# A change to a kernel

A Trainium2 kernel in raw Bass. Each change is traced through the code before it is run; then its result is given, and at the end why.

## The inputs

From the reference program:

~~~python
D_MODEL = 1024
BATCH = 1
SEQ = 256
DEPTH = 2
HEAD_DIM_ATTN = 64
N_HEADS_SB = 8
N_HEADS_DIL = 8
WIDTH_SB = N_HEADS_SB * HEAD_DIM_ATTN
WIDTH_DIL = N_HEADS_DIL * HEAD_DIM_ATTN
ATTN_WIDTH = WIDTH_SB + WIDTH_DIL
DIL_CONFIGS = ((128, 1), (512, 4), (2048, 16))
Q_BLOCK = 128
NUM_BUCKETS = 32
MAX_DISTANCE = 2048
N_HEADS_MLSTM = 8
HEAD_DIM_MLSTM = D_MODEL // N_HEADS_MLSTM
MLSTM_WIDTH = N_HEADS_MLSTM * HEAD_DIM_MLSTM
MLSTM_CHUNK = 128
CONV_WIDTH = 4
FORGET_BIAS_LO = 3.0
FORGET_BIAS_HI = 6.0
D_FF = 2816
N_EVEN = (DEPTH + 1) // 2
N_ODD = DEPTH // 2
EPS = 1e-6
N_EVEN_2 = (DEPTH + 1) // 2
N_ODD_2 = DEPTH // 2
HEAD_DIM = 64
NEG = -1e30
BIG = 1e30
NORM_EPS = 1e-6
N_BUCKETS = 32
MAX_DISTANCE_2 = 1024
N_BIAS_HEADS = 8
NSA_HEADS = 8
NSA_KV_HEADS = 2
NSA_GROUP = NSA_HEADS // NSA_KV_HEADS
CMP_LEN = 32
CMP_STRIDE = 16
CMP_HIDDEN = 256
SLC_BLOCK = 64
SLC_TOPN = 16
NSA_WINDOW = 512
NSA_QBLOCK = 128
MOBA_HEADS = 8
MOBA_BLOCK = 256
MOBA_TOPK = 3
MLA_HEADS = 4
def setup_inputs(seed=0):
    out = dict(first_inputs(seed))
    for name, value in second_inputs(seed + 1).items():
        if name != "x":
            out[name + "_2"] = value
    return out
def setup_inputs(seed=0):
    import zlib
    import numpy as np
    out = dict(_drawn_inputs(seed))
    spreads = {}
    factors = {'mlstm_head_g': 3.473,
     'rel_table_2': 3.129,
     'final_norm_2': 8.362,
     'norm_mix_2': 8.0,
     'norm_ffn_2': 3.498,
     'nsa_pos_k_2': 8.0,
     'nsa_pos_v_2': 8.0,
     'nsa_ck_w1_2': 4.53,
     'nsa_ck_w2_2': 5.074,
     'mla_q_norm_2': 8.0,
     'mla_kv_norm_2': 8.0,
     'mla_w_q_up_2': 3.111,
     'swa_sinks_2': 46.57}
    for name, (base, spread) in spreads.items():
        noise = np.random.default_rng([zlib.crc32(name.encode()), seed]).standard_normal(out[name].shape)
        drawn = base * np.exp(spread * noise) if base else spread * noise
        out[name] = jnp.asarray(drawn.astype(out[name].dtype))
    for name, factor in factors.items():
        out[name] = (out[name] * factor).astype(out[name].dtype)
    return out
~~~

## The kernel

This version passes the check below. Parts that the changes do not touch are left out, as marked.

~~~python
import math
from contextlib import ExitStack
import numpy as np
import concourse.bass as bass
from concourse import mybir
F32 = mybir.dt.float32
F32R = mybir.dt.float32r
ALU = mybir.AluOpType
ACT = mybir.ActivationFunctionType
AX = mybir.AxisListType
P = 128
T = 256
TT = T // P
D = 1024
KT = D // P
DH = 64
H = 8
# ... lines 18 to 20 left out
FE = 512
EC = FE // 256
W3 = 3 * P
NCMP = 15
NEG = -1e30
# ... lines 26 to 28 left out
GAINBUFS = 4
# ... lines 30 to 37 left out
    scaled = np.log(np.maximum(d, 1).astype(np.float32) / np.float32(16)) / np.float32(math.log(max_distance / 16))
    log_part = 16 + (scaled * np.float32(16)).astype(np.int32)
    return np.where(d < 16, d, np.minimum(log_part, 31))
C_IDENT = 0
# ... lines 42 to 50 left out
C_EPS = C_LOWER + 16
# ... lines 52 to 58 stand in the diff
    c[:, C_IDENT:C_IDENT + P] = np.eye(P)
    c[:, C_MSTRICT:C_MSTRICT + P] = (j > p)[:, :P]
    for at, mask in ((C_STICK, np.where(j > p, 0, NEG)), (C_MINCL, j >= p)):
# ... lines 62 to 67 left out
    inv = np.float32(10000.0) ** (-np.arange(0, 64, 2, dtype=np.float32) / np.float32(64))
# ... lines 69 to 71 left out
    a = np.arange(4)
# ... lines 73 to 78 stand in the diff
    count = (d <= 128) * 1 + (d % 4 == 0) * 1 + (d % 16 == 0) * 1
# ... lines 80 to 83 left out
    rows = np.zeros((32, 5, W3), np.float32)
# ... lines 85 to 92 left out
def spread(ap, axis, n):
    dims = [list(x) for x in ap.ap]
    return bass.AP(ap.tensor, ap.offset, dims[:axis] + [[0, n]] + dims[axis:])
def build(nc, I, out):
    ctx = ExitStack()
    with ctx:
        def sb(name, shape, dt=F32):
# ... lines 100 to 109 left out
        nrm = sb("nrm", [P, TT, D])
        xh = sb("xh", [P, KT, T], F32R)
        xl = sb("xl", [P, KT, T], F32R)
        const = sb("const", [P, NCONST])
# ... lines 114 to 116 left out
        biasT = sb("biasT", [P, H, W3])
        big_addr = -(-nc.sbuf_base // 32) * 32
        big = sb("big", [P, 8192])
# ... lines 120 to 126 left out
        small = sb("small", [P, 512])
        aux = sb("aux", [P, 1664])
# ... lines 129 to 132 left out
        psum = ctx.enter_context(nc.psum_tensor("psum", [P, 8, 512], F32))
# ... lines 134 to 144 left out
        piece_used = sem("piece_used")
        split = sem("piece_split")
        high = sem("high")
# ... lines 148 to 155 left out
        bias_in = sem("bias_in")
# ... lines 157 to 177 left out
        zeroed = sem("keys_padded")
# ... lines 179 to 182 left out
        scaled = sem("outputs_scaled")
# ... lines 184 to 192 left out
        comp_pe, comp_act, comp_dve = trio("compress")
        cmp_pe, cmp_act, cmp_dve = trio("cmp")
# ... lines 195 to 208 left out
        ident = const[:, C_IDENT:C_IDENT + P]
        def cols(w, c0, n):
            return w[:, c0:c0 + n].rearrange("(k p) n -> p k n", p=P)
        def slot(n, shape):
            k, w = shape
            return ring[n % RING][:, 0:k * w].rearrange("p (k w) -> p k w", k=k)
# ... lines 215 to 233 left out
        GU, DN, GUM = (KT, 256), (2, D), (KT // 2, FE)
# ... lines 235 to 263 left out
        wide_flat = wide[:, :, :, :].rearrange("p a h w -> p (a h w)")
# ... lines 265 to 267 left out
        S_NMX, S_SUM, S_INV = 88, 104, 120
        S_G = 136
        S_COL, S_THR, S_DEN = 184, 200, 216
        S_MG = 136
# ... lines 272 to 277 stand in the diff
        pad_b = [bias_flat[0:8, W3 + 512 * i:W3 + 512 * (i + 1)] for i in range(2)]
# ... lines 279 to 285 left out
        M_PRE, M_V = 0, 4096
# ... lines 287 to 293 stand in the diff
            return big[:, at:at + TT * w].rearrange("p (t w) -> p t w", t=TT)
        def big_t(at, m):
            return big[:, at + m * T:at + (m + 1) * T]
        def t2(at, scale=1.0):
            return [("TT", 0, 256, big[:, at:at + 512], scale)]
        def zpad(tile, pairs, scale=1.0):
            return ("Z", 0, pairs * P, tile, scale)
        def n1(dst, c=0, scale=1.0):
            return ("N", c, dst.shape[2], dst, scale)
# ... lines 303 to 309 left out
        def gview(at):
            return small[:, at:at + 48].rearrange("p (t w) -> p t w", t=TT)
        PROJ = {
# ... lines 313 to 321 left out
            "even": [qgroup(0, N_Q, 0.125), qgroup(1, N_Q, 0.125),
# ... lines 323 to 329 stand in the diff
            "odd": [[n1(big_n(O_CQ, 256))], [n1(big_n(O_CKV, P)), n1(big_n(O_KR, 64), P)],
# ... lines 331 to 333 left out
        PROJ_AT, at = {}, 0
# ... lines 335 to 343 left out
        def pair_heads(qat, keys):
            def products(p, t):
                q, n = big[:, qat + p * T + t * P:qat + p * T + (t + 1) * P], (t + 1) * P
                return [(0, 2 * n, q, padded(keys, p)[:, :, 0:n], True, True)]
            return products
# ... lines 349 to 353 left out
        def mla_heads(p, t):
            got, n = [], (t + 1) * P
            for i, h in enumerate(next_to(p)):
                qrT = aux[0:64, A_QRT + h * T + t * P:A_QRT + h * T + (t + 1) * P]
                got.append((i * n, i * n + n, big_t(O_QNT, h)[:, t * P:(t + 1) * P], big_t(O_KNT, h)[:, 0:n], True, False))
# ... lines 359 to 377 stand in the diff
                            lambda h, t: big_n(O_V, P)[:, t, 64 * (h // 4):64 * (h // 4) + 64],
                            H, 64, 512, pad=S_PAD + 32),
        }
        PADDED = [name for name in SOFT if SOFT[name]["pad"] is not None]
        at, steps = 0, 0
        for i, spec in enumerate(SOFT.values()):
# ... lines 384 to 389 stand in the diff
        stream = []
        def add(name, *args, gains=0, pieces=()):
            STAGES.append((name, args, gains))
            stream.extend(pieces)
# ... lines 394 to 420 left out
        for layer in range(2):
            add("norm", "ada", gains=3)
# ... lines 423 to 432 stand in the diff
                add("latent", pieces=[("one", cols(I["mla_w_q_up_2"][0], 0, 768), (2, 768)),
# ... lines 434 to 443 left out
        for name, _, _ in STAGES:
            INSTANCE.append(seen.get(name, 0))
            seen[name] = INSTANCE[-1] + 1
        GAINS = []
# ... lines 448 to 466 left out
        def boundary(eng, s):
# ... lines 468 to 473 stand in the diff
        @block.sync
        def _(sp):
            def load(n, src, shape):
                if n >= RING:
                    sp.wait_ge(piece_used, n - RING + 1)
                sp.dma_start(slot(n, shape), src).then_inc(loaded[n % RING], 16)
# ... lines 480 to 509 left out
        def _(pool):
# ... lines 511 to 577 left out
            for s, (name, args, used) in enumerate(STAGES):
                if name == "setup":
# ... lines 580 to 583 left out
                    for i in range(3):
                        pool.dma_start(rowbuf[i], spread(onerow[i], 1, P)).then_inc(rows_out, 16)
# ... lines 586 to 588 left out
                if name == "project":
                    for tile in {"attn": (big[:, QA:QA + 2048], big[:, KD:KD + 2048]),
# ... lines 591 to 596 stand in the diff
                    small_in(aux[0:64, 16:144], I["mlstm_conv_w"][0].rearrange("j (t p) -> (j t) p", p=P))
# ... lines 598 to 617 left out
                for _ in range(used):
                    if g < len(GAINS):
# ... lines 620 to 634 stand in the diff
        def early(s):
# ... lines 636 to 648 left out
                eng.wait_ge(tile_done, ran(s, "residual") + 1)
# ... lines 650 to 674 left out
        R_LOC, R_SLOTW, R_AFF = 800, 808, 900
# ... lines 676 to 689 left out
        hid = nrm[:, :, :].rearrange("p t (h w) -> p t h w", h=H)
# ... lines 691 to 698 stand in the diff
            def mm(out_, lhsT, rhs, start, stop, **kw):
                return pe.matmul(out_, lhsT, rhs, start=start, stop=stop, **kw)
            def piece_in(n):
                pe.wait_ge(loaded[n % RING], slot_count(n))
            def used(last, n):
                last.then_inc(piece_used, 1)
                pe.wait_ge(piece_used, n + 1)
                pe.nop().then_inc(split, 1)
# ... lines 707 to 827 left out
            def stick(s, k):
# ... lines 829 to 852 left out
                pe.wait_ge(zeroed, 4)
# ... lines 854 to 860 left out
            def soft_attention(s, k, names):
                run = pairs_of(names)
# ... lines 863 to 869 stand in the diff
                def scores_read(name, p):
                    pe.wait_ge(biased, SOFT[name]["step0"] + SOFT[name]["steps"] * p + 2)
# ... lines 872 to 881 left out
                def values(name, p, side):
# ... lines 883 to 885 left out
                    if p == 0 and side == 0:
                        pe.wait_ge(scaled, 2 * a["index"])
                    pt, c = PT[side], slice(h * a["dv"], (h + 1) * a["dv"])
# ... lines 889 to 903 stand in the diff
                pe.wait_ge(extra_in, EXTRA["mlstm"])
# ... lines 905 to 951 left out
            def residual(s, k, kind, coef):
                if k == 0:
# ... lines 954 to 1014 stand in the diff
# ... lines 1015 to 1091 left out
            def moe(s, k, layer):
# ... lines 1093 to 1209 left out
                give_back(3)
# ... lines 1211 to 1218 stand in the diff
                    fns[name](s, INSTANCE[s], *args)
                boundary(pe, s + 1)
        @block.scalar
        def _(act):
            steps = [0]
            def link(ins):
                steps[0] += 1
                ins.then_inc(act_step, 1)
                act.wait_ge(act_step, steps[0])
            def high_part(n, shape):
                act.wait_ge(loaded[n % RING], slot_count(n))
                if n >= PARTS:
                    act.wait_ge(piece_used, n - PARTS + 1)
                w = shape[0] * shape[1]
                act.activation(wh[n % PARTS][:, 0:w], ring[n % RING][:, 0:w], ACT.Copy).then_inc(high, 1)
# ... lines 1234 to 1346 left out
            def project(s, k, name):
                widths = WIDTHS[name]
                act.wait_ge(ada_out, 16 * {"attn": 3, "mlstm": 9}.get(name, 12))
                for j, pieces in enumerate(PROJ[name]):
# ... lines 1351 to 1354 left out
                    for kind, c, m, dst, scale in pieces:
# ... lines 1356 to 1365 left out
                        elif kind == "Z":
                            n = m // P
                            both_ = dst.rearrange("p (j h t) -> p j h t", j=n, h=2)
                            src = psum[:, b, at:at + n * T].rearrange("p (j t) -> p j t", j=n)
                            act.activation(both_[0:64, :, 0, :], src[0:64], ACT.Copy, scale=scale)
                            dst, src = both_[64:P, :, 1, :], src[64:P]
                            at += n * T
                        else:
                            dst = dst.rearrange("p (i o t) -> p i o t", i=2, o=2)
# ... lines 1375 to 1381 stand in the diff
                    high_part(PIECE0[s] + j, GU)
                early_highs(s)
            def residual(s, k, kind, coef):
# ... lines 1385 to 1410 left out
            def soft_attention(s, k, names):
                run = pairs_of(names)
                for i, (name, p) in enumerate(run):
# ... lines 1414 to 1421 left out
                    act.wait_ge(p_turned, 2 * j + 1)
# ... lines 1423 to 1428 stand in the diff
                    if i == len(run) - 2:
                        for j, shape in enumerate(early(s + 2)):
                            high_part(PIECE0[s] + j, shape)
            def gates(s, k):
                act.wait_ge(gates_dve, 2)
                link(act.activation(aux[0:8, A_L:A_L + T], aux[0:8, A_F:A_F + T], ACT.Abs))
                link(act.activation(aux[0:8, A_L:A_L + T], aux[0:8, A_L:A_L + T], ACT.Exp, scale=-1.0))
# ... lines 1436 to 1445 left out
            def mlstm(s, k):
                def outputs(h):
                    act.wait_ge(ml_pe, 3 * h + 5 if h < H - 1 else 3 * H)
                    act.activation(raw[:, :, h, :], psum[:, 4 + h % 2, 0:2 * VW].rearrange("p (t w) -> p t w", t=TT),
                                   ACT.Copy).then_inc(ml_act, 1)
                for h in range(H):
                    act.wait_ge(ml_dve, 4 * h + 2)
                    act.activation(mE[h % 2], mE[h % 2], ACT.Exp, scale=-1.0).then_inc(ml_act, 1)
                    if h >= 1:
                        outputs(h - 1)
                    if h == 3:
                        for j, shape in enumerate(early(s + 2)):
                            high_part(PIECE0[s] + j, shape)
# ... lines 1459 to 1475 stand in the diff
                                   accum_out=stat[:, t:t + 1])
# ... lines 1477 to 1482 left out
                act.wait_ge(piece_used, n + 1)
# ... lines 1484 to 1497 left out
            def router(s, k):
                for t in range(TT):
                    act.activation(rows_h[:, t, :], nrm[:, t, :], ACT.Copy).then_inc(rows_high, 1)
                act.wait_ge(route_pe, 3 * k + 1)
                act.activation(route[0:E, R_AFF:R_AFF + T], psum[0:E, 0, 0:T], ACT.Sigmoid).then_inc(route_act, 1)
                act.activation(stat[:, 7:8], const[:, C_EPS:C_EPS + 1], ACT.Silu)
            def final(s, k):
                norm(s, k, None)
# ... lines 1506 to 1513 stand in the diff
                    fns[name](s, INSTANCE[s], *args)
# ... lines 1515 to 1517 left out
            act.dma_start(out.rearrange("(t p) d -> p t d", p=P), nrm[:, :, :]).then_inc(out_done, 16)
            act.wait_ge(out_done, 16)
        @block.vector
        def _(dve):
            steps = [0]
            def link(ins):
                steps[0] += 1
                ins.then_inc(dve_step, 1)
                dve.wait_ge(dve_step, steps[0])
            def mark(ins, signal, value):
                ins.then_inc(signal, 1)
                dve.wait_ge(signal, value)
            def tt(out_, a, b, op):
                return dve.tensor_tensor(out_, a, b, op)
# ... lines 1532 to 1606 left out
            def low_part(s, n, shape):
                dve.wait_ge(high, SPLIT0[s] + n - PIECE0[s] + 1)
                w = shape[0] * shape[1]
                tt(low[n % RING][:, 0:w], ring[n % RING][:, 0:w], wh[n % PARTS][:, 0:w].bitcast(F32), ALU.subtract)\
                    .then_inc(split, 1)
# ... lines 1612 to 1772 left out
            def biased_scores(name, p):
                a = SOFT[name]
                if a["bias"] and p == 0:
                    dve.wait_ge(bias_in, {"dilated": 32, "sliding": 96}.get(name, 64))
                j, at = a["pair0"] + p, a["step0"] + a["steps"] * p
                ha, hb = a["pair"](p)
# ... lines 1779 to 1785 stand in the diff
                                             in0=psum[:, bank, 0:2 * (hi - lo)].rearrange("p (h w) -> p h w", h=2),
                                             scalar=a["scale"], in1=add, op0=ALU.mult, op1=ALU.add).then_inc(biased, 1)
# ... lines 1788 to 1799 left out
            def scaled_values(name):
# ... lines 1801 to 1805 left out
                if a["pad"] is not None:
                    total = small[:, a["pad"] + 16:a["pad"] + 32].rearrange("p (t h) -> p h t", t=TT)
                    dve.wait_ge(pad_act, PADDED.index(name) + 1)
# ... lines 1809 to 1814 left out
                for t in range(TT):
# ... lines 1816 to 1822 stand in the diff
                        link(tt(part, y, f, ALU.mult))
# ... lines 1824 to 1832 stand in the diff
                    if j:
                        dve.wait_ge(headout, 2 * j)
                    dve.tensor_copy(PT[1][:, :], psum[:, 3, 0:W3]).then_inc(p_read_dve, 1)
                    if i + 2 < len(run):
                        biased_scores(*run[i + 2])
                    if i == len(run) - 1:
                        for j, shape in enumerate(early(s + 2)):
# ... lines 1840 to 1845 stand in the diff
# ... lines 1846 to 1873 left out
            def mlstm(s, k):
# ... lines 1875 to 1907 left out
                dve.tensor_reduce(den[:, 1, :], sq[:, 1], AX.X, ALU.add).then_inc(ml_dve, 1)
# ... lines 1909 to 1912 left out
                for t in range(TT):
                    ins = tt(nrm[:, t, :], nrm[:, t, :], gain[g % GAINBUFS][:, :], ALU.mult)
                    if t == TT - 1:
                        mark(ins, gain_used, g + 1)
# ... lines 1917 to 1968 stand in the diff
                sin = const[:, C_SIN + 32 * t:C_SIN + 32 * t + 32]
# ... lines 1970 to 2081 left out
            def final(s, k):
# ... lines 2083 to 2090 stand in the diff
                if name in fns:
# ... lines 2092 to 2105 left out
    I = {name: nc.dram_tensor(f"in_{name}", a.shape, F32, kind="ExternalInput").ap() for name, a in arrays.items()}
# ... lines 2107 to 2110 left out
~~~

## The check

Each version is built for the chip and then run in the instruction-level simulator with its race detector on. The run must end, and the outputs must be finite and agree with the reference within bounds. A version can fail by a data race, a semaphore race, a deadlock, NaN or inf, wrong values, a read of memory that it has not written, or a refusal by the build. The simulator fills memory that was never written with NaN and refuses most reads of bytes that still belong to an earlier tile.

## Change 1, to the kernel above

~~~diff
--- before.py
+++ after.py
@@ -52,7 +52,8 @@
 C_FLIP = C_EPS + 1
 C_IOTA = C_FLIP + P
 C_EPS4 = C_IOTA + P
-NCONST = C_EPS4 + 1
+C_BLOCK = C_EPS4 + 1
+NCONST = C_BLOCK + H
 def shape_constants():
     c = np.zeros((P, NCONST), np.float32)
     p, j = np.arange(P)[:, None], np.arange(T)[None, :]
@@ -73,6 +74,7 @@
     c[:, C_LOWER:C_LOWER + 16] = (a[None, :] < a[:, None]).reshape(1, 16)
     c[:, C_EPS] = EPS
     c[:, C_EPS4] = 4 * EPS
+    c[:, C_BLOCK:C_BLOCK + H] = p // 16 == np.arange(H)[None, :]
     c[:, C_FLIP:C_FLIP + P] = np.eye(P)[::-1]
     c[:, C_IOTA:C_IOTA + P] = np.arange(P)[None, :]
     d = 255 - np.arange(W3)
@@ -272,6 +274,7 @@
         S_PAD = 440
         S_RW, S_R = 232, 360
         S_SOFT = (88, 232)
+        S_CMP = (280, 296, 312)
         R_DIL, R_REL, R_PAD, R_PADMASK, R_END = 0, W3, 5 * W3, 5 * W3 + 512, 5 * W3 + 1024
         bias_flat = biasT[:, :, :].rearrange("p h w -> p (h w)")
         PAD_AE = 4096
@@ -287,7 +290,7 @@
         N_Q, N_KC, N_VC, N_VS, N_VW, N_KS, N_KW, N_QB, N_VB = 0, 1024, 1280, 1536, 1792, 2048, 2560, 3072, 4096
         WIDE_K = 4096
         N_F = 5632
-        (N_POS, N_U, N_GT, N_KCMP, N_VCMP) = (6656, 6720, 7232, 7360, 7376)
+        N_POS, N_U, N_GT, N_KCMP, N_CS, N_CPT, N_GV = 6656, 6720, 7232, 7360, 7392, 7648, 7904
         (O_Q, O_K, O_V, O_CQ, O_CKV, O_KR, O_QM, O_KVM, O_QNT, O_KNT) = (
             0, 1024, 1280, 1536, 2048, 2304, 2432, 3968, 6016, 7040)
         def big_n(at, w):
@@ -323,7 +326,7 @@
                      [("T", 0, P, big_t(N_KC, 0), 1.0), ("T", P, P, big_t(N_VC, 0), 1.0)],
                      [zpad(big[:, N_KS:N_KS + 512], 1), n1(big_n(N_VS, P), P)],
                      [zpad(big[:, N_KW:N_KW + 512], 1), n1(big_n(N_VW, P), P)],
-                     [n1(gview(S_G))],
+                     [("N", 0, 24, gview(S_G), None)],
                      t2(N_QB, 0.125), t2(N_QB + 512, 0.125),
                      [zpad(wide_flat[:, WIDE_K:WIDE_K + 1024], 2)], [zpad(wide_flat[:, WIDE_K + 1024:WIDE_K + 2048], 2)],
                      n256(N_VB, 512, 0), n256(N_VB, 512, 1)],
@@ -359,19 +362,19 @@
                 got.append((i * n, i * n + n, qrT, aux[0:64, A_KRT:A_KRT + n], False, True))
             return got
         vmla = big_n(O_KVM, 1024).rearrange("p t (h w) -> p t h w", h=MH)
-        def soft(products, pair, v, heads, dv, dst, bias=True, scale=1.0, pad=None, gate=None):
+        def soft(products, pair, v, heads, dv, dst, bias=True, scale=1.0, pad=None, gate=None, added=False):
             return dict(products=products, pair=pair, v=v, heads=heads, pairs=heads // 2, dv=dv, dst=dst, bias=bias,
-                        scale=scale, pad=pad, gate=gate)
+                        scale=scale, pad=pad, gate=gate, added=added)
         SOFT = {
             "dilated": soft(pair_heads(QD, big[:, KD:KD + 2048]), next_to,
                             lambda h, t: big_n(VD, 512)[:, t, 64 * h:64 * h + 64], H, 64, 512),
+            "moba": soft(pair_heads(N_QB, wide_flat[:, WIDE_K:WIDE_K + 2048]), next_to,
+                         lambda h, t: big_n(N_VB, 512)[:, t, 64 * h:64 * h + 64], H, 64, 512),
             "selected": soft(group_heads(N_Q, big[:, N_KS:N_KS + 512]), across,
                              lambda h, t: big_n(N_VS, P)[:, t, 64 * (h // 4):64 * (h // 4) + 64], H, 64, 0, gate=1),
             "window": soft(group_heads(N_Q, big[:, N_KW:N_KW + 512]), across,
                            lambda h, t: big_n(N_VW, P)[:, t, 64 * (h // 4):64 * (h // 4) + 64],
-                           H, 64, 0, gate=2, pad=S_PAD),
-            "moba": soft(pair_heads(N_QB, wide_flat[:, WIDE_K:WIDE_K + 2048]), next_to,
-                         lambda h, t: big_n(N_VB, 512)[:, t, 64 * h:64 * h + 64], H, 64, 512),
+                           H, 64, 0, gate=2, pad=S_PAD, added=True),
             "mla": soft(mla_heads, next_to, lambda h, t: vmla[:, t, h, P:2 * P], MH, P, 0, bias=False,
                         scale=192.0 ** -0.5),
             "sliding": soft(group_heads(O_Q, wide_flat[:, WIDE_K:WIDE_K + 512]), across,
@@ -384,6 +387,9 @@
             spec["index"], spec["pair0"], spec["step0"], spec["steps"] = i, at, steps, 4 if spec["pad"] is None else 5
             spec["nmx"], spec["sum"], spec["inv"] = (S_SOFT[i % 2] + 16 * j for j in range(3))
             at, steps = at + spec["pairs"], steps + spec["pairs"] * spec["steps"]
+        EVEN_RUN = ("moba", "selected", "window")
+        def low_bank(name, j):
+            return 6 if name in EVEN_RUN else 6 + j % 2
         def pairs_of(names):
             return [(name, p) for name in names for p in range(SOFT[name]["pairs"])]
         STAGES = []
@@ -423,10 +429,9 @@
             add("turn")
             if layer == 0:
                 add("project", "even", pieces=linear_slots(I["ev_w_in_2"][0], EVEN_IN))
-                add("compress", pieces=[("one", w1[half * 1024:half * 1024 + 1024, :].rearrange("(k p) n -> p k n", p=P), GU)
-                                        for w1 in (I["nsa_ck_w1_2"][0], I["nsa_cv_w1_2"][0]) for half in range(2)])
-                add("cmp")
-                add("soft", ("selected", "window", "moba"))
+                add("soft", EVEN_RUN, pieces=[("one", w1[half * 1024:half * 1024 + 1024, :]
+                                               .rearrange("(k p) n -> p k n", p=P), GU)
+                                              for w1 in (I["nsa_ck_w1_2"][0], I["nsa_cv_w1_2"][0]) for half in range(2)])
                 mixer_end(I["ev_w_out_2"][0], ("residual", "gate", None))
             else:
                 add("project", "odd", pieces=linear_slots(I["od_w_in_2"][0], ODD_IN))
@@ -468,6 +473,7 @@
             if not JOINED[s]:
                 eng.drain().then_inc(crossed, 1)
                 eng.wait_ge(crossed, CROSSED[s])
+        ZEROED = {"dilated": 4, "moba": 10, "mla": 12}
         def ran(s, *names):
             return sum(n in names for n, _, _ in STAGES[:s])
         block = ctx.enter_context(nc.Block())
@@ -591,6 +597,10 @@
                                  "even": (big[:, N_KS:N_KS + 1024], wide_flat[:, WIDE_K:WIDE_K + 2048]),
                                  "odd": (wide_flat[:, WIDE_K:WIDE_K + 512],)}.get(args[0], ()):
                         pad_keys(tile)
+                    if args[0] == "even":
+                        pool.wait_ge(zeroed, ZEROED["moba"] - 2)
+                        pool.memset(big[:, N_KCMP:N_KCMP + 32], 0.0).then_inc(zeroed, 1)
+                        pool.memset(big[:, N_GV:N_GV + 256], 0.0).then_inc(zeroed, 1)
                 if name == "project" and args[0] == "mlstm":
                     small_in(aux[0:8, 0:1], I["mlstm_b_gates"][0, 0:8].rearrange("(p a) -> p a", a=1))
                     small_in(aux[0:8, 1:2], I["mlstm_b_gates"][0, 8:16].rearrange("(p a) -> p a", a=1))
@@ -620,15 +630,16 @@
                         load_gain(g)
                         g += 1
         PIECE0, n_piece, extra = [], 0, iter(())
-        SLOTS = {"outproj": 4, "compress": 4, "latent": 2}
+        def raw_pieces(name, args):
+            return 2 if name == "latent" else 4 if name == "soft" and args[0] == EVEN_RUN else 0
         SQ0, n_sq = [], 0
         for name, args, _ in STAGES:
             PIECE0.append(n_piece)
             SQ0.append(n_sq)
             n_piece += (3 * args[0] if name == "ffn" else 6 * E if name == "moe" else len(PROJ[args[0]]) if name == "project"
-                        else SLOTS.get(name, 0))
+                        else 4 if name == "outproj" else raw_pieces(name, args))
             n_sq += 2 if name in ("norm", "final") or (name == "residual" and args[0] == "norm") else 0
-        SPLIT0 = [PIECE0[s] - sum(SLOTS.get(n, 0) for n, _, _ in STAGES[:s] if n != "outproj")
+        SPLIT0 = [PIECE0[s] - sum(raw_pieces(n, a) for n, a, _ in STAGES[:s])
                   for s in range(len(STAGES))]
         SPREAD0 = [sum(a[0] in ("ada", "gate") for n, a, _ in STAGES[:s] if n in ("norm", "residual"))
                    for s in range(len(STAGES))]
@@ -691,8 +702,10 @@
         qm = big[:, O_QM:O_QM + 1536].rearrange("p (t h w) -> p t h w", t=TT, h=MH)
         blocksF = [big[:, N_F + 480 * i:N_F + 480 * (i + 1)].rearrange("p (j v n) -> p j v n", j=16, v=2)
                    for i in range(2)]
-        cS = wide_flat[:, 0:256].rearrange("p (h t n) -> p h t n", h=H, t=TT)
-        cPT = wide_flat[:, 1024:3072]
+        cS = big[:, N_CS:N_CS + 256].rearrange("p (t h n) -> p t h n", t=TT, h=H)
+        cPT = big[:, N_CPT:N_CPT + 256]
+        kcmp = big[:, N_KCMP:N_KCMP + 32]
+        vblock = big[:, N_U:N_U + 512]
         cqT = wide_flat[:, 0:3 * T].rearrange("p (k t) -> p k t", t=T)
         @block.tensor
         def _(pe):
@@ -863,7 +876,7 @@
                 def scores(name, p):
                     a = SOFT[name]
                     j = a["pair0"] + p
-                    for t, bank in ((1, j % 2), (0, 6 + j % 2)):
+                    for t, bank in ((1, j % 2), (0, low_bank(name, j))):
                         for lo, hi, q, key, first, end in a["products"](p, t):
                             last = mm(psum[:, bank, lo:hi], q, key, first, end)
                     last.then_inc(score, 1)
@@ -889,15 +902,25 @@
                     mm(psum[:, 4, c], pt[:, 0:P], a["v"](h, 0), True, True)
                     mm(psum[:, 5, c], pt[:, P:T], a["v"](h, 0), True, False)
                     mm(psum[:, 5, c], pt[:, T:W3], a["v"](h, 1), False, True).then_inc(headout, 1)
-                pe.wait_ge(zeroed, {"dilated": 4, "selected": 8, "mla": 10}[names[0]])
+                pe.wait_ge(zeroed, ZEROED[names[0]])
+                even = names == EVEN_RUN
+                if even:
+                    turn_positions()
                 scores(*run[0])
+                if even:
+                    scores_read(*run[0])
                 scores(*run[1])
+                if even:
+                    for part in range(2):
+                        hidden_blocks(s, part)
                 for i, pair in enumerate(run):
                     turn_probs(*pair, 0)
                     turn_probs(*pair, 1)
                     if i + 2 < len(run):
-                        scores_read(*pair)
+                        scores_read(*run[i + 1] if even else pair)
                         scores(*run[i + 2])
+                    if even:
+                        compressed(s, i)
                     values(*pair, 0)
                     values(*pair, 1)
             def gates(s, k):
@@ -954,61 +977,59 @@
                     turn_pads()
                 if kind == "gate":
                     spread_vector(GAIN0[s], 4).then_inc(spread_pe, 1)
-            def compress(s, k):
+            def turn_positions():
                 pe.wait_ge(extra_in, EXTRA["even"])
-                pe.transpose(psum[:, 0, 0:32], aux[0:32, 0:P], ident[0:32, 0:32])
-                pe.transpose(psum[:, 0, 32:64], aux[0:32, P:2 * P], ident[0:32, 0:32]).then_inc(comp_pe, 1)
-                pe.wait_ge(comp_dve, 9)
-                for i in range(2):
-                    for half in range(2):
-                        n = PIECE0[s] + 2 * i + half
-                        piece_in(n)
-                        w = slot(n, GU)
-                        for kt in range(KT):
-                            j = half * KT + kt
-                            last = mm(psum[0:30, 1 + i, 0:256], blocksF[i][:, j, :, :], w[:, kt, :],
-                                      j == 0, j == 15)
-                        used(last, n)
-                pe.wait_ge(comp_act, 1)
-                for i in range(2):
-                    for half in range(2):
-                        at = N_U + 256 * i + P * half
-                        last = pe.transpose(psum[:, 3, (2 * i + half) * 30:(2 * i + half + 1) * 30],
-                                            big[0:30, at:at + P], ident[0:30, 0:30])
-                last.then_inc(comp_pe, 1)
-                pe.wait_ge(comp_dve, 10)
-                for v in range(2):
-                    for half in range(2):
-                        g = N_GT + 30 * half + NCMP * v
-                        mm(psum[64 * v:64 * v + 64, 4, 0:NCMP], aux[:, 256 + 64 * half:320 + 64 * half],
-                           big[:, g:g + NCMP], half == 0, half == 1)
-                for v in range(2):
-                    for half in range(2):
-                        g = N_GT + 60 + 30 * half + NCMP * v
-                        last = mm(psum[0:NCMP, 5, 64 * v:64 * v + 64], big[:, g:g + NCMP],
-                                  aux[:, 384 + 64 * half:448 + 64 * half], half == 0, half == 1)
-                last.then_inc(comp_pe, 1)
-            def cmp_attention(s, k):
-                for h in range(H):
-                    p0, c = 64 * (h // 4), N_Q + (h % 4) * T
+                pe.transpose(psum[:, 7, 0:32], aux[0:32, 0:P], ident[0:32, 0:32])
+                pe.transpose(psum[:, 7, 32:64], aux[0:32, P:2 * P], ident[0:32, 0:32]).then_inc(comp_pe, 1)
+            def hidden_blocks(s, part):
+                i, half = part // 2, part % 2
+                pe.wait_ge(comp_dve, 5 + 4 * i)
+                n = PIECE0[s] + part
+                piece_in(n)
+                w = slot(n, GU)
+                for kt in range(KT):
+                    j = half * KT + kt
+                    last = mm(psum[0:30, 7, 256 * i:256 * i + 256], blocksF[i][:, j, :, :], w[:, kt, :], j == 0, j == 15)
+                used(last, n)
+            def compressed(s, i):
+                if i < 2:
+                    hidden_blocks(s, 2 + i)
+                if i == 3:
+                    pe.wait_ge(comp_act, 1)
+                    for part in range(4):
+                        at = N_U + P * part
+                        last = pe.transpose(psum[:, 7, part * 30:(part + 1) * 30], big[0:30, at:at + P],
+                                            ident[0:30, 0:30])
+                    last.then_inc(comp_pe, 1)
+                if i == 4:
+                    pe.wait_ge(comp_dve, 10)
+                    for v in range(2):
+                        for half in range(2):
+                            g = N_GT + 30 * half + NCMP * v
+                            mm(psum[64 * v:64 * v + 64, 7, 0:NCMP], aux[:, 256 + 64 * half:320 + 64 * half],
+                               big[:, g:g + NCMP], half == 0, half == 1)
+                    for v in range(2):
+                        for half in range(2):
+                            g = N_GV + 64 * (2 * half + v)
+                            last = mm(psum[64 * v:64 * v + 64, 7, 64:128], big[:, g:g + 64],
+                                      aux[:, 384 + 64 * half:448 + 64 * half], half == 0, half == 1)
+                    last.then_inc(comp_pe, 1)
+                if i == 5:
+                    pe.wait_ge(comp_dve, 13)
+                    for g in range(4):
+                        for t in range(TT):
+                            q, at = N_Q + g * T + t * P, 32 * (2 * g + t)
+                            last = mm(psum[:, 7, at:at + 32], big[:, q:q + P], kcmp, True, True)
+                    last.then_inc(cmp_pe, 1)
+                if i == 7:
+                    pe.wait_ge(cmp_act, 1)
                     for t in range(TT):
-                        at = (2 * h + t) * 16
-                        last = mm(psum[:, (0, 7)[h // 4], at:at + NCMP], big[p0:p0 + 64, c + t * P:c + (t + 1) * P],
-                                  big[p0:p0 + 64, N_KCMP:N_KCMP + NCMP], True, True)
-                last.then_inc(cmp_pe, 1)
-                pe.wait_ge(cmp_act, 2)
-                for i in range(2 * H):
-                    last = pe.transpose(psum[0:NCMP, 1 + i // 4, (i % 4) * P:(i % 4 + 1) * P],
-                                        cS[:, i // 2, i % 2, 0:NCMP], ident)
-                last.then_inc(cmp_pe, 1)
-                pe.wait_ge(cmp_act, 3)
-                for h in range(H):
-                    for t in range(TT):
-                        i = 2 * h + t
-                        v = N_VCMP + 64 * (h // 4)
-                        last = mm(psum[:, 5 + t, 64 * h:64 * h + 64], cPT[0:NCMP, i * P:(i + 1) * P],
-                                  big[0:NCMP, v:v + 64], True, True)
-                last.then_inc(cmp_pe, 1)
+                        last = pe.transpose(psum[:, 7, t * P:(t + 1) * P], cS[:, t].rearrange("p h n -> p (h n)"), ident)
+                    last.then_inc(cmp_pe, 1)
+                if i in (8, 9):
+                    t = i - 8
+                    pe.wait_ge(cmp_dve, 2 + t)
+                    mm(psum[:, 7, :], cPT[:, t * P:(t + 1) * P], vblock, True, True).then_inc(cmp_pe, 1)
             def latent(s, k):
                 pe.wait_ge(lat_dve, 1)
                 for t in range(TT):
@@ -1211,8 +1232,7 @@
                 give_back_last()
             fns = {"setup": setup, "turn": turn, "ffn": ffn, "moe": moe, "project": project, "outproj": outproj,
                    "stick": stick, "soft": soft_attention, "gates": gates, "mlstm": mlstm, "norm": norm,
-                   "residual": residual, "compress": compress, "cmp": cmp_attention, "latent": latent,
-                   "router": router}
+                   "residual": residual, "latent": latent, "router": router}
             pe.wait_ge(const_in, 16)
             for s, (name, args, _) in enumerate(STAGES):
                 if name in fns:
@@ -1375,7 +1395,10 @@
                             src = psum[64:P, b, :].rearrange("p (i t) -> p i t", i=2)
                             act.activation(dst[:, :, 1, :], src, ACT.Copy, scale=scale)
                             dst, src = dst[:, :, 0, :], psum[0:64, b, :].rearrange("p (i t) -> p i t", i=2)
-                        last = act.activation(dst, src, ACT.Copy, scale=scale)
+                        if scale is None:
+                            last = act.activation(dst, src, ACT.Sigmoid)
+                        else:
+                            last = act.activation(dst, src, ACT.Copy, scale=scale)
                     last.then_inc(proj_read, 1)
             def outproj(s, k):
                 for j in range(len(early(s)), 4):
@@ -1423,6 +1446,13 @@
                     if j:
                         act.wait_ge(headout, 2 * j - 1)
                     act.activation(PT[0][:, :], psum[:, 2, 0:W3], ACT.Copy).then_inc(p_read_act, 1)
+                    if names == EVEN_RUN and i == 2:
+                        act.wait_ge(piece_used, PIECE0[s] + 4)
+                        act.activation(big[0:30, N_U:N_U + 512], psum[0:30, 7, :], ACT.Gelu_apprx_tanh)\
+                            .then_inc(comp_act, 1)
+                    if names == EVEN_RUN and i == 6:
+                        act.wait_ge(cmp_dve, 1)
+                        act.activation(cS, cS, ACT.Exp).then_inc(cmp_act, 1)
                     if p == a["pairs"] - 1 and a["pad"] is not None:
                         act.wait_ge(pad_dve, PADDED.index(name) + 1)
                         act.activation(small[:, S_R:S_R + 16], small[:, S_R:S_R + 16], ACT.Exp).then_inc(pad_act, 1)
@@ -1459,17 +1489,6 @@
                 outputs(H - 1)
                 act.wait_ge(ml_dve, 4 * H + 1)
                 root_mean(small[:, S_DEN:S_DEN + 16], P).then_inc(ml_act, 1)
-            def compress(s, k):
-                act.wait_ge(piece_used, PIECE0[s] + 4)
-                act.activation(big[0:30, N_U:N_U + 512].rearrange("p (a b) -> p a b", a=2), psum[0:30, 1:3, 0:256],
-                               ACT.Gelu_apprx_tanh).then_inc(comp_act, 1)
-            def cmp_attention(s, k):
-                act.activation(gview(S_G), gview(S_G), ACT.Sigmoid).then_inc(cmp_act, 1)
-                act.wait_ge(cmp_dve, 1)
-                act.activation(cS, cS, ACT.Exp).then_inc(cmp_act, 1)
-                act.wait_ge(cmp_pe, 2)
-                act.activation(cPT[0:NCMP, :], psum[0:NCMP, 1:5, :].rearrange("p b w -> p (b w)"), ACT.Copy)\
-                    .then_inc(cmp_act, 1)
             def latent(s, k):
                 for t in range(TT):
                     act.activation(nrm[:, t, 0:256], big_n(O_CQ, 256)[:, t, :], ACT.Square,
@@ -1506,8 +1525,7 @@
             ones = const[:, C_ONES:C_ONES + 1]
             fns = {"setup": setup, "norm": norm, "turn": turn, "ffn": ffn, "moe": moe, "project": project,
                    "outproj": outproj, "residual": residual, "stick": stick, "soft": soft_attention, "gates": gates,
-                   "mlstm": mlstm, "compress": compress, "cmp": cmp_attention, "latent": latent,
-                   "router": router, "final": final}
+                   "mlstm": mlstm, "latent": latent, "router": router, "final": final}
             act.wait_ge(const_in, 16)
             for s, (name, args, _) in enumerate(STAGES):
                 if name in fns:
@@ -1779,7 +1797,7 @@
                 hs = slice(ha, hb + 1, hb - ha)
                 nmx = small[:, a["nmx"]:a["nmx"] + 16].rearrange("p (h t) -> p h t", t=TT)
                 dve.wait_ge(score, j + 1)
-                tiles = ((1, P, W3, j % 2), (0, 0, P, 6 + j % 2))
+                tiles = ((1, P, W3, j % 2), (0, 0, P, low_bank(name, j)))
                 for t, lo, hi, bank in tiles:
                     add = biasT[:, hs, lo:hi] if a["bias"] else spread(const[:, C_CAUSAL + lo:C_CAUSAL + hi], 1, 2)
                     dve.scalar_tensor_tensor(out=wide[:, 0, hs, lo:hi],
@@ -1816,7 +1834,7 @@
                     y = psum[:, 4 + t, :].rearrange("p (h w) -> p h w", h=heads)
                     o = nrm[:, t, a["dst"]:a["dst"] + 512].rearrange("p (h w) -> p h w", h=heads)
                     f = spread(inv[:, :, t], 2, dv)
-                    if a["gate"] is None:
+                    if not a["added"]:
                         tt(o, y, f, ALU.mult).then_inc(scaled, 1)
                     else:
                         part = wide_flat[:, 3072 + 512 * t:3584 + 512 * t].rearrange("p (h w) -> p h w", h=heads)
@@ -1824,9 +1842,15 @@
                         dve.wait_ge(scaled, 2 * a["index"])
                         tt(o, o, part, ALU.add).then_inc(scaled, 1)
             def soft_attention(s, k, names):
-                run = pairs_of(names)
+                run, even = pairs_of(names), names == EVEN_RUN
+                if even:
+                    positions()
                 biased_scores(*run[0])
+                if even:
+                    blocks(0)
                 biased_scores(*run[1])
+                if even:
+                    blocks(1)
                 for i, (name, p) in enumerate(run):
                     j = SOFT[name]["pair0"] + p
                     dve.wait_ge(p_turned, 2 * j + 2)
@@ -1840,6 +1864,8 @@
                             low_part(s, PIECE0[s] + j, shape)
                     if p == SOFT[name]["pairs"] - 1:
                         scaled_values(name)
+                    if even:
+                        compressed(i)
             def gate_of(c):
                 return gview(S_G).rearrange("p t (h c) -> p h t c", c=3)[:, :, :, c]
             def gates(s, k):
@@ -1917,52 +1943,66 @@
                     else:
                         link(ins)
                 tt(nrm[:, :, :], nrm[:, :, :], oM, ALU.mult)
-            def compress(s, k):
-                pos = big[:, N_POS:N_POS + 64]
+            def positions():
                 dve.wait_ge(comp_pe, 1)
-                mark(dve.tensor_copy(pos, psum[:, 0, 0:64]), comp_dve, 1)
-                for i, at in enumerate((N_KC, N_VC)):
+                mark(dve.tensor_copy(big[:, N_POS:N_POS + 64], psum[:, 7, 0:64]), comp_dve, 1)
+                dve.memset(cS, NEG)
+            def blocks(i):
+                at = (N_KC, N_VC)[i]
+                for v in range(2):
+                    for odd in range(2):
+                        p0 = 64 * v
+                        part = big[p0:p0 + 64, at + odd:at + odd + 1]
+                        tokens = bass.AP(part.tensor, part.offset, [list(part.ap[0]), [2, 16], [16, NCMP]])
+                        place = big[p0:p0 + 64, N_POS + 32 * i + odd:N_POS + 32 * i + 32:2]
+                        tt(blocksF[i][64 * odd:64 * odd + 64, :, v, :], tokens, spread(place, 2, NCMP), ALU.add)\
+                            .then_inc(comp_dve, 1)
+            def compressed(i):
+                mx, sums, inv = (small[:, at:at + 16].rearrange("p (t h) -> p t h", t=TT) for at in S_CMP)
+                if i == 3:
+                    dve.wait_ge(comp_pe, 2)
+                    for part in range(4):
+                        to = big[:, N_GV + 64 * part:N_GV + 64 * part + 64].rearrange("p (a n) -> p a n", a=4)
+                        at = 60 + NCMP * part
+                        dve.tensor_copy(to[:, :, 0:NCMP], spread(psum[:, 7, at:at + NCMP], 1, 4))
+                    dve.tensor_copy(big[:, N_GT:N_GT + 60], psum[:, 7, 0:60]).then_inc(comp_dve, 1)
+                if i == 4:
+                    dve.wait_ge(comp_pe, 3)
                     for v in range(2):
-                        for odd in range(2):
-                            p0 = 64 * v
-                            part = big[p0:p0 + 64, at + odd:at + odd + 1]
-                            tokens = bass.AP(part.tensor, part.offset, [list(part.ap[0]), [2, 16], [16, NCMP]])
-                            place = pos[p0:p0 + 64, 32 * i + odd:32 * i + 32:2]
-                            tt(blocksF[i][64 * odd:64 * odd + 64, :, v, :], tokens, spread(place, 2, NCMP), ALU.add)\
-                                .then_inc(comp_dve, 1)
-                dve.wait_ge(comp_pe, 2)
-                mark(dve.tensor_copy(big[:, N_GT:N_GT + 120], psum[:, 3, 0:120]), comp_dve, 10)
-                dve.wait_ge(comp_pe, 3)
-                dve.tensor_copy(big[:, N_KCMP:N_KCMP + NCMP], psum[:, 4, 0:NCMP])
-                dve.tensor_copy(big[0:NCMP, N_VCMP:N_VCMP + P], psum[0:NCMP, 5, 0:P])
-            def cmp_attention(s, k):
-                dve.wait_ge(bias_in, 64)
-                link(dve.memset(cS, NEG))
-                dve.wait_ge(cmp_pe, 1)
-                for v in range(2):
-                    g = slice(4 * v, 4 * v + 4)
-                    ps = psum[:, (0, 7)[v], 0:256].rearrange("p (h t n) -> p h t n", h=H, t=TT)
-                    for t, n in ((0, 7), (1, NCMP)):
-                        lo = P * t + 31
-                        link(tt(cS[:, g, t, 0:n], ps[:, g, t, 0:n], biasT[:, g, lo:lo + 16 * (n - 1) + 1:16],
-                                ALU.add))
-                mx = small[:, S_NMX:S_NMX + 16].rearrange("p (h t) -> p h t", t=TT)
-                sums = small[:, S_SUM:S_SUM + 16].rearrange("p (h t) -> p h t", t=TT)
-                inv = small[:, S_INV:S_INV + 16].rearrange("p (h t) -> p h t", t=TT)
-                link(dve.tensor_reduce(mx, cS, AX.X, ALU.max))
-                link(dve.tensor_scalar(mx, mx, -1e20, None, ALU.max))
-                for t in range(TT):
-                    ins = tt(cS[:, :, t, :], cS[:, :, t, :], spread(mx[:, :, t], 2, 16), ALU.subtract)
-                ins.then_inc(cmp_dve, 1)
-                dve.wait_ge(cmp_act, 2)
-                link(dve.tensor_reduce(sums, cS, AX.X, ALU.add))
-                link(dve.tensor_scalar(sums, sums, 1e-30, None, ALU.max))
-                link(dve.reciprocal(inv, sums))
-                link(tt(inv, inv, gate_of(0), ALU.mult))
-                dve.wait_ge(cmp_pe, 3)
-                for t in range(TT):
-                    tt(nrm[:, t, 0:512].rearrange("p (h w) -> p h w", h=H),
-                       psum[:, 5 + t, :].rearrange("p (h w) -> p h w", h=H), spread(inv[:, :, t], 2, 64), ALU.mult)
+                        rows, at = slice(64 * v, 64 * v + 64), N_KCMP + 16 * v
+                        dve.tensor_copy(big[rows, at:at + NCMP], psum[rows, 7, 0:NCMP]).then_inc(comp_dve, 1)
+                    tt(vblock.rearrange("p (h w) -> p h w", h=H), spread(psum[:, 7, 64:128], 1, H),
+                       spread(const[:, C_BLOCK:C_BLOCK + H], 2, 64), ALU.mult).then_inc(comp_dve, 1)
+                if i == 5:
+                    dve.wait_ge(cmp_pe, 1)
+                    ps = psum[:, 7, 0:256].rearrange("p (g t v n) -> p g t v n", g=4, t=TT, v=2)
+                    for v in range(2):
+                        heads = slice(4 * v, 4 * v + 4)
+                        for t, n in ((0, 7), (1, NCMP)):
+                            lo = P * t + 31
+                            ins = tt(cS[:, t, heads, 0:n], ps[:, :, t, v, 0:n],
+                                     biasT[:, heads, lo:lo + 16 * (n - 1) + 1:16], ALU.add)
+                    link(ins)
+                    link(dve.tensor_reduce(mx, cS, AX.X, ALU.max))
+                    link(dve.tensor_scalar(mx, mx, -1e20, None, ALU.max))
+                    tt(cS, cS, spread(mx, 3, 16), ALU.subtract).then_inc(cmp_dve, 1)
+                if i == 7:
+                    dve.wait_ge(cmp_act, 1)
+                    link(dve.tensor_reduce(sums, cS, AX.X, ALU.add))
+                    link(dve.tensor_scalar(sums, sums, 1e-30, None, ALU.max))
+                    link(dve.reciprocal(inv, sums))
+                    link(tt(inv, inv, gview(S_G).rearrange("p t (h c) -> p t h c", c=3)[:, :, :, 0], ALU.mult))
+                    dve.wait_ge(cmp_pe, 2)
+                    dve.tensor_copy(cPT, psum[:, 7, 0:256]).then_inc(cmp_dve, 1)
+                if i in (8, 9):
+                    t = i - 8
+                    part = wide_flat[:, 3072 + 512 * t:3584 + 512 * t].rearrange("p (h w) -> p h w", h=H)
+                    o = nrm[:, t, 0:512].rearrange("p (h w) -> p h w", h=H)
+                    dve.wait_ge(cmp_pe, 3 + t)
+                    ins = tt(part, psum[:, 7, :].rearrange("p (h w) -> p h w", h=H), spread(inv[:, t, :], 2, 64), ALU.mult)
+                    mark(ins, cmp_dve, 3 + t)
+                    dve.wait_ge(scaled, 2 * SOFT["selected"]["index"] + 2)
+                    link(tt(o, o, part, ALU.add))
             def rope(x_, t, tmp):
                 heads = x_.shape[1] if len(x_.shape) == 3 else 0
                 cos = const[:, C_COS + 32 * t:C_COS + 32 * t + 32]
@@ -2083,8 +2123,7 @@
                 norm(s, k, None)
             fns = {"setup": setup, "norm": norm, "turn": turn, "ffn": ffn, "moe": moe, "project": project,
                    "outproj": outproj, "residual": residual, "stick": stick, "soft": soft_attention, "gates": gates,
-                   "mlstm": mlstm, "compress": compress, "cmp": cmp_attention,
-                   "latent": latent, "router": router, "final": final}
+                   "mlstm": mlstm, "latent": latent, "router": router, "final": final}
             dve.wait_ge(const_in, 16)
             dve.wait_ge(x_in, 16)
             for s, (name, args, _) in enumerate(STAGES):
~~~

### Trace

1. The hunks in order.
   - Constants: C_BLOCK, [P, 8], a head-block mask.
   - small: S_CMP at 280, 296, 312.
   - big: new map for N_KCMP, N_CS, N_CPT, N_GV.
   - Projection: gates get scale None, hence Sigmoid.
   - SOFT: moba moved before selected, and `added` is new.
   - EVEN_RUN and low_bank: bank 6 only for the even run.
   - Stages: compress and cmp removed; their four raw weight pieces go to the even soft stage.
   - ZEROED; two pool memsets.
   - raw_pieces replaces SLOTS in PIECE0 and SPLIT0.
   - Views cS, cPT, kcmp, vblock.
   - PE: scores, turn_positions, hidden_blocks, compressed.
   - ACT: gelu at i=2, exp at i=6, Sigmoid.
   - DVE: positions, blocks, compressed, scaled_values. Function tables shrink.

2. Layout of big: N_POS 6656-6720, N_U 6720-7232, N_GT 7232-7292, N_KCMP 7360-7392, N_CS 7392-7648, N_CPT 7648-7904, N_GV 7904-8160. The tile has 8192 columns and blocksF ends at 6592, so the pieces are disjoint. vblock reuses N_U; its write follows comp_pe 3, which follows the transposes that read N_U. Closed.

3. Does zeroed add up? Attn has two padded tiles for 4, so 2 per tile; even adds 4 to give 8. The pool waits for 8, then two memsets give 10. Odd has one tile, giving 12. ZEROED says 4, 10, 12. DVE writes to kcmp and N_GV follow comp_pe, which follows the PE wait for 10, so they are ordered behind the memsets.

4. Does single bank 6 race between pairs? `scores(*run[0])`, `scores_read(*run[0])`, `scores(*run[1])`. In the loop, `scores_read(*run[i + 1] if even else pair)` comes before scores of run[i+2]. At i=0, run[1]'s read is required; DVE has issued biased_scores(run[1]) before its loop. At i=5, run[6] was biased in DVE trip 4. The last trip with scores is i=9. SOFT order now equals run order, so step0 rises with the run. No cycle and no overlap.

5. Bank 7 and comp_dve. positions gives 1, blocks(0) gives 5, blocks(1) gives 9. hidden_blocks waits 5 for parts 0 and 1, and 9 for parts 2 and 3. Part 0 starts at j=0 and part 1 ends at j=15. The second group's start at columns 256:512 clears the bank's bits only after the first group has finished; the Trainium skill (PSUM) says the bits clear and the data stays. ACT gelu waits for piece_used at PIECE0+4, after part 3 in PE trip 1. PE trip 3 waits for comp_act 1; DVE copies and makes 10; PE trip 4 waits for 10; DVE makes 11, 12, 13; PE trip 5 waits for 13. Each rewrite of bank 7 has a wait on its last reader.

6. Later bank 7 chain: PE trip 5 raises cmp_pe to 1, DVE trip 5 raises cmp_dve to 1, ACT trip 6 raises cmp_act to 1, PE trip 7 raises cmp_pe to 2, and DVE trip 7 copies cPT to make cmp_dve 2. PE trip 8 makes 3, DVE marks 3, PE trip 9 waits for 3, DVE waits for cmp_pe 4. All run forward, so no deadlock here. Wait for scaled: selected index 2 gives 6, reached by scaled_values at DVE trip 7. The window product waits for 2*3=6 and comes after the linked adds.

7. Are the values right? N_GV column group 2*half+v takes source 60+15*(2*half+v), matching 30 columns per transpose with 15 per v. Four copies of 16 put head 4v+a at partitions 64v+16a, matching `p // 16 == h`. The cS layout (t, h, n) transposes to partition 16h+n. kcmp holds v in columns 16v with the other half zero, and the output is read as (g, t, v, n). Column 15 in N_GV is memset to zero, so no unwritten bytes enter. cS is memset to NEG before use, and later linked DVE steps separate it from the reduction.

8. Piece numbering for stages that prefetch. Previously soft had no pieces. The soft code for ACT, unchanged, runs at i == len(run) - 2: `for j, shape in enumerate(early(s + 2)): high_part(PIECE0[s] + j, shape)`. On DVE, also unchanged: `low_part(s, PIECE0[s] + j, shape)`. The target is the stage s+2, whose own ACT code starts at `for j in range(len(early(s)), 4)`, the outproj. With zero pieces in soft and turn, PIECE0[s] equals PIECE0[s+2]. Does this still hold? raw_pieces now returns 4 for soft with EVEN_RUN, so PIECE0[s+2] = PIECE0[s] + 4, and the prefetch names raw pieces 0 and up instead of the outproj pieces.

9. Could a count stop or correct that? Let n0 = PIECE0[s]. high_part(n0) waits for `loaded[n0 % RING] >= slot_count(n0)`, long satisfied since hidden_blocks already consumed n0. It waits for piece_used at n0-PARTS+1, also satisfied. It then reads ring[n0 % RING]. After part 0 raised piece_used to n0+1, SP may load n0+RING into that very slot; its guard is only `piece_used, n - RING + 1` = n0+1. ACT trip 10 waits on nothing about that DMA's completion. SP's write and ACT's read are unordered.

10. Does a particular RING save it? RING and PARTS are in omitted lines. If RING is 4, slot n0 % 4 is also the outproj slot, so the bytes might be the right ones, but the wait is one load too low, and the read still has no order with the landing DMA. With another RING the slot holds something else as well. SPLIT0[s] = SPLIT0[s+2], since the four raw pieces cancel, so the high and split counts stay in step: no hang, just the wrong slot and wait. DVE's low_part reads the same ring slot behind high only, so it inherits the missing order. Per the Trainium skill (DMA), only the full increment shows that the data landed; no such wait exists for load n0+RING.

11. The body of early is left out. If it were empty for the even outproj, the fault would vanish; nothing printed suggests that, and the outproj loop's use of len(early(s)) points to a prefetch. JOINED and some pool waits are also left out.

12. Forecast: the compressed chain and bank sharing hold up. The fault met first is the stale piece index in the prefetch at the end of the even soft stage, giving a ring read unordered with SP's refill, on every schedule; wrong weights would be second. A data race is expected.

Verdict before the run: it fails with a data race (chance of passing: 20 in 100).

### Result

The version failed with a data race.

~~~text
RaceCondition: Single-core race (core 0)
READ(ring1) without proper synchronization with prior op WRITE(ring1) that updates slot1_loaded to 608, but this READ only waited on slot1_loaded >= 592. The prior op is SDMA packets on HWDGE queue of SP (qSPDynamicHW) engines 0,1,2,3,4,5,6,7,8,9,10,11,12,13,14,15 (#188 on engine 0).
Prior Instruction I-434 :  SP DMACopy wait:S[piece_used]>=182 out=[dt.float32@ring1_set:[[2048, 128], [256, 8], [1, 256]]] in=[dt.float32@in_ev_w_out_2_set+256:[[1024, 128], [131072, 8], [1, 256]]] queue=qSPDynamicHW mode=Copy oob_is_err=True cce_op=AluOpType.bypass single_packet=False ant_dge_precooked=True  update:S[slot1_loaded]+=16
Current Instruction I-16787 : ACT Activation wait:S[piece_used]>=178 out=[dt.float32r@wh1_set:[[2048, 128], [1, 2048]]] in=[dt.float32@ring1_set:[[2048, 128], [1, 2048]], 0, 1, 0] func=ActivationFunctionType.Copy  update:S[high]++1
~~~

## Trying a fix

Steps 8 and 9 name this fault. The ACT read of `ring1` waits for 592 and `piece_used` 178, raw piece 181; SP's write to 608, waiting for 182, is outproj piece 186. Prefetches need `PIECE0[s + 2]`, and `low_part` needs `s + 2` to keep its `high` count.

~~~diff
--- before.py
+++ after.py
@@ -1459,5 +1459,5 @@
                     if i == len(run) - 2:
                         for j, shape in enumerate(early(s + 2)):
-                            high_part(PIECE0[s] + j, shape)
+                            high_part(PIECE0[s + 2] + j, shape)
             def gates(s, k):
                 act.wait_ge(gates_dve, 2)
@@ -1862,5 +1862,5 @@
                     if i == len(run) - 1:
                         for j, shape in enumerate(early(s + 2)):
-                            low_part(s, PIECE0[s] + j, shape)
+                            low_part(s + 2, PIECE0[s + 2] + j, shape)
                     if p == SOFT[name]["pairs"] - 1:
                         scaled_values(name)
~~~

Both prefetches now name the outproj pieces, so ACT waits for the load that it reads, and `SPLIT0[s + 2]` leaves the `high` counts as they were. The four raw pieces are used by PE trip 1, so the waits on `piece_used` can be met. Other soft runs have no pieces and keep their numbers. The main risk is a later fault in left-out code, such as a use of `small` columns that overlaps `S_CMP`. Chance of passing: 77 in 100.

The patched version passed the check.

The run confirms that naming the output projection's pieces, with `s + 2` in `low_part`, closes the race; the `S_CMP` overlap, a guess at left-out code, did not show. The patch cures the fault and keeps both the prefetch and the change. Neither hunk was tested alone, and the patched version was not run on a chip. ACT's `mlstm` keeps `PIECE0[s] + j`, harmless while that stage has no pieces.

## Why change 1 failed

The rule comes from the message and the Trainium skill (DMA): a reader of a ring slot must be ordered after the full count of the load that it reads, as ACT's `high_part` is by its own wait and DVE's `low_part` through `high`. Before the change the soft stage had no pieces, so `PIECE0[s]` and `PIECE0[s + 2]` were equal.

A chip would be harmed: the refill is unordered, and even a landed one puts piece 186 where 185 belongs.

The trace in hindsight. Steps 8 and 9 decided it.

Step 6 is false in "The window product waits for 2*3=6": the product `link(tt(part, y, f, ALU.mult))` of each `t` is issued before the wait for 6 of the same `t`, which stands between it and the add into `o`.

Step 10's open RING settles at 5 and PARTS at 4: 186 fits slot 1 and the `piece_used` wait of 182, and 181 fits the wait of 178. Its RING-4 branch, where the bytes "might be the right ones", does not apply. The wrong weights that the forecast ranks second come from the same lines; they were not run on their own, and the patched version has them repaired.

Step 11 rested on the left-out body of `early`; the message shows that it is not empty for this stage.

To carry over. When a stage gains weight pieces of its own, recheck every prefetch that names a later stage's pieces through this stage's `PIECE0`: the index shifts, and the ring slot and the load count it waits for can shift with it.
